# A change to a kernel

A Trainium2 kernel in raw Bass. Each change is traced through the code before it is run; then its result is given, and at the end why.

## The inputs

From the reference program:

~~~python
D_MODEL = 1024
BATCH = 1
SEQ = 512
DEPTH = 2
DEC_BATCH = 8
DEC_SEQ = 4
PAST_LEN = 4096
PAGE_SIZE = 128
D_MIX = 2 * D_MODEL
D_CONV = D_MIX // 2
D_SSD = D_MIX - D_CONV
SSD_HEAD_DIM = 64
SSD_HEADS = D_SSD // SSD_HEAD_DIM
SSD_GROUPS = 2
SSD_HEADS_PER_GROUP = SSD_HEADS // SSD_GROUPS
SSD_STATE = 128
SSD_CONV = 4
SSD_CHUNK = 128
SHORT_CONV = 3
D_XBC = D_SSD + 2 * SSD_GROUPS * SSD_STATE
D_IN_PROJ = 3 * D_CONV + D_SSD + D_XBC + SSD_HEADS
D_FF = 2816
N_EXPERTS = 8
TOP_K = 2
D_FF_EXPERT = D_FF // TOP_K
N_DENSE = (DEPTH + 1) // 2
N_MOE = DEPTH // 2
EPS = 1e-6
kernel_name = 'hymba_style_shortconv_ssd_hybrid_step'
~~~

The reference program's inputs, by name, type and shape:

~~~text
x_prompt: float32 [1, 512, 1024]
x_sample: float32 [8, 4, 1024]
c_prompt: float32 [1, 1024]
c_sample: float32 [8, 1024]
state_conva: float32 [2, 8, 2, 1024]
state_convb: float32 [2, 8, 3, 1536]
state_ssm: float32 [2, 8, 16, 64, 128]
ada_w: float32 [2, 1024, 6144]
ada_b: float32 [2, 6144]
norm_pre_mix: float32 [2, 1024]
norm_post_mix: float32 [2, 1024]
norm_pre_ffn: float32 [2, 1024]
norm_post_ffn: float32 [2, 1024]
w_in: float32 [2, 1024, 5648]
w_out: float32 [2, 2048, 1024]
conva_w: float32 [2, 3, 1024]
convb_w: float32 [2, 4, 1536]
convb_b: float32 [2, 1536]
dt_bias: float32 [2, 16]
a_log: float32 [2, 16]
d_skip: float32 [2, 16]
ssd_norm: float32 [2, 1024]
ffd_w_gate: float32 [1, 1024, 2816]
ffd_w_up: float32 [1, 1024, 2816]
ffd_w_down: float32 [1, 2816, 1024]
moe_router: float32 [1, 1024, 8]
moe_w_gate: float32 [1, 8, 1024, 1408]
moe_w_up: float32 [1, 8, 1024, 1408]
moe_w_down: float32 [1, 8, 1408, 1024]
~~~

## The kernel

This version passes the check below. Parts that the changes do not touch are left out, as marked.

~~~python
from contextlib import ExitStack
import numpy as np
import concourse.bass as bass
from concourse import mybir
ALU = mybir.AluOpType
ACT = mybir.ActivationFunctionType
F32 = mybir.dt.float32
F32R = mybir.dt.float32r
AX_X = mybir.AxisListType.X
P = 128
D = 1024
KT = D // P
SEQ = 512
NB, TS = 8, 4
NS = NB * TS
T = SEQ + NS
HALF = T // 2
DEPTH = 2
HEADS, HD, NST = 16, 64, 128
GROUPS = 2
GH = HEADS // GROUPS
GT = KT // GROUPS
CH = 128
NCH = SEQ // CH
XBC = 12
# ... lines 26 to 29 left out
MAXU = (2 * T + NE * (CAP - 1)) // CAP
SLAB = KT * P
SLABMAX = FT * P
EPS = 1e-6
# ... lines 34 to 36 left out
SUP, ADA_FIRST, ADA_RING = 4, KT, 4
SUPT = 4 * SUP
EARLY, GAP = 0, 3
def columns(*fields):
    at, out = 0, {}
    for name, n in fields:
        out[name] = (at, at + n)
        at += n
# ... lines 45 to 52 stand in the diff
LAYER_PAIRS = (N_XBC + N_MIX + 2 * KT) // 2 + NEXP[0] * EP
RAWS, RING = 3, 4
RAW_COLS, RING_COLS = 4 * SLAB, 4 * 4 * P
HALF_CHUNK, D0, D1, REST = 5, 6, 7, 8
LOADS = (0, 1, 2, 3, 4, HALF_CHUNK, REST, D0, D1)
BUFFER = {0: 0, 1: 1, 2: 2, 3: 0, 4: 1, HALF_CHUNK: RAWS, REST: 2, D0: 0, D1: 1}
# ... lines 59 to 69 left out
GROUPS_OF = group_table()
# ... lines 71 to 82 left out
        self.sem, self.engine, self.base, self.n = sem, engine, 0, 0
    def step(self, ins):
        ins.then_inc(self.sem, 1)
        self.n += 1
# ... lines 87 to 96 left out
def hybrid_decoder(nc, xT, cT, pack, const, count, w_router, s_conva, s_convb, s_ssm, w_ada, w_xbc, w_mix, w_out, w_gu0, w_dn0, w_gu1,
                   w_dn1, yT, o_ap, o_bp, o_sp, o_as, o_bs, o_ss):
# ... lines 99 to 104 stand in the diff
        def sem(name):
            return ctx.enter_context(nc.semaphore(name))
        with ExitStack() as over_pairs:
            wlr = sb("wlr", [P, RING, RING_COLS], F32R, over_pairs)
        raw = sb("raw", [P, 2, SLABMAX])
# ... lines 110 to 113 left out
        tables = sb("tables", [P, 2 * SLAB])
        cst = sb("cst", [P, NCONST])
        par = sb("par", [P, DEPTH, NPACK])
# ... lines 117 to 125 left out
        h_hi = sb("h_hi", [P, KT, T], F32R)
        h_lo = sb("h_lo", [P, KT, T], F32R)
        xreg = sb("xreg", [P, KT * T])
        wreg = sb("wreg", [P, 6480])
        with ExitStack() as first_mods:
            adaw0 = sb("adaw0", [P, ADA_FIRST, SUP * 512], F32, first_mods)
        with ExitStack() as other_mods:
            sb("beside_narrow", [P, 2 * KT * HEADS], F32, other_mods)
            adaw = sb("adaw", [P, ADA_RING, SUP * 512], F32, other_mods)
        with ExitStack() as mixer:
# ... lines 136 to 142 stand in the diff
        with ExitStack() as experts:
# ... lines 144 to 173 left out
        ps = ctx.enter_context(nc.psum_tensor("ps", [P, 8, 512], F32))
        def con(name):
            a, b = CONST[name]
            return cst[:, a:b]
        def prm(layer, name):
            a, b = PACK[name]
            return par[:, layer, a:b]
        def view(buf, at, *shape):
            v = buf[:, at:at + int(np.prod(shape))]
            if len(shape) == 2:
                v = v.rearrange("p (a b) -> p a b", a=shape[0])
            if len(shape) == 3:
                v = v.rearrange("p (a b c) -> p a b c", a=shape[0], b=shape[1])
            return v
# ... lines 188 to 191 left out
        def over(v, n):
            return v.unsqueeze(len(v.shape)).broadcast_to([*v.shape, n])
        ident, tri, ones = con("ident"), con("tri"), con("ones").to_broadcast([P, P])
        x = view(xreg, 0, KT, T)
        xs = mix[:, 0:KT, :]
        z = mix[:, XBC:XBC + KT, :]
        B0, C0 = KT, KT + GROUPS
# ... lines 199 to 202 left out
        E = view(xreg, 0, GH, CH)
        Ce = view(xreg, 1024, GH, CH)
        S = view(xreg, 2048, GROUPS, GH * HD)
        xdt = view(xreg, 3072, GH * HD)
        xe = view(xreg, 3584, GH * HD)
        Bt = view(xreg, 4096, NST)
# ... lines 209 to 240 stand in the diff
        sp_l = view(wreg, 4371, 5, HEADS)
        sp_r = view(wreg, 4451, 5, HEADS)
        nar_t = gc_s
# ... lines 244 to 283 left out
        raw_landed = [sem("raw_landed0"), sem("raw_landed1")]
        hi_split = sem("hi_split")
        lo_split = sem("lo_split")
# ... lines 287 to 290 left out
        ada_out = sem("ada_out")
        cond_ready = sem("cond_ready")
        sq_ready, stat_done, rstd_ready = sem("sq_ready"), sem("stat_done"), sem("rstd_ready")
        smp_ready, t_ready, hhi_ready, h_ready = sem("smp_ready"), sem("t_ready"), sem("hhi_ready"), sem("h_ready")
        x_ready = sem("x_ready")
        act_steps, dve_steps = sem("act_steps"), sem("dve_steps")
        narhi_ready, nar_ready, nar_done, nar_taken = (sem("narhi_ready"), sem("nar_ready"), sem("nar_done"),
                                                       sem("nar_taken"))
# ... lines 299 to 307 stand in the diff
        seq_in = [sem("seq_in0"), sem("seq_in1")]
# ... lines 309 to 312 left out
        windows_out, state_out, x_back, spill_out = (sem("windows_out"),
                                                                 sem("state_out"), sem("x_back"), sem("spill_out"))
        hidhi_ready, hid_ready = sem("hidhi_ready"), sem("hid_ready")
        logits_done, router_x, router_e = sem("logits_done"), sem("router_x"), sem("router_e")
        y_out, staged, units_free = sem("y_out"), sem("staged"), sem("units_free")
# ... lines 318 to 322 left out
        fetch_now, load_now = sem("fetch_now"), sem("load_now")
# ... lines 324 to 336 left out
        FIRST, USES = [], []
        pair = 0
        for L in range(DEPTH):
# ... lines 340 to 361 left out
        def _(sp):
            sp.dma_start(cond[:, :, :].rearrange("p k b -> p (k b)"), cT).then_inc(params_in, 16)
            sp.dma_start(cst[:, :], const).then_inc(params_in, 16)
# ... lines 365 to 380 stand in the diff
                    with sp.Fori(0, FT) as j:
                        load_pair(u * EP + j + first["exp"], lambda s: w_gu0[e, j * 2 + s], SLAB)
                    with sp.Fori(0, N_DOWN // 2) as j:
# ... lines 384 to 430 left out
        def _(pool):
# ... lines 432 to 439 left out
            for L in range(DEPTH):
# ... lines 441 to 451 left out
                pool.wait_ge(h_ready, (2 * L + 1) * KT)
                for g in range(GROUPS):
                    pool.dma_start(S0[:, g, :], s_ssm[L, 0, g]).then_inc(seq_in[g], 16)
# ... lines 455 to 467 stand in the diff
                    for g in range(GROUPS):
                        pool.wait_ge(seq_new, i * 2 + (g + 1 + 2 * NB * L))
                        pool.dma_start(o_ss[L, i, g], S0[:, g, :]).then_inc(seq_out[g], 16)
                    for g in range(GROUPS):
                        pool.wait_ge(seq_out[g], i * 16 + (16 + 16 * NB * L))
                        pool.dma_start(S0[:, g, :], s_ssm[L, (i + 1) % NB, g]).then_inc(seq_in[g], 16)
                pool.wait_ge(ya_ready, KT * (L + 1))
                pool.wait_ge(units_free, (KT + 1) * (L + 1))
                pool.dma_start(o_sp[L], xreg[:, 2048:3072]).then_inc(state_out, 16)
# ... lines 477 to 533 left out
        def _(act):
# ... lines 535 to 576 left out
            for L in range(DEPTH):
                first = FIRST[L]
# ... lines 579 to 581 left out
                    nc.scalar.activation(sq[:, k, :], x[:, k, :], ACT.Square).then_inc(sq_ready, 1)
# ... lines 583 to 589 stand in the diff
                nc.scalar.activation(sp_l, sp_t, ACT.Ln).then_inc(dt_e, 1)
                load_silu()
                with act.Fori(0, N_XBC // 2) as i:
                    for s in range(2):
                        t = i * 2 + s
                        used(i + first["xbc"], s)
                        act.wait_ge(conv_done, t + (1 + (XBC + KT) * L))
                        nc.scalar.copy(halves(ub[:, 3:3 + T]), bank(s)).then_inc(taken[s], 1)
# ... lines 598 to 620 stand in the diff
                    act.wait_ge(taken[0], mB + 2)
                    nc.scalar.copy(ya_hi[:, i, :], ya_f).then_inc(yahi_ready, 1)
                    hi(mB + 1, 0, SLAB)
                    used(mB, 1)
                    nc.scalar.copy(halves(mix[:, i + XBC, :]), bank(1)).then_inc(taken[1], 1)
                    hi(mB + 1, 1, SLAB)
                act.wait_ge(taken[1], first["outA"] + 1)
                load_silu()
                with act.Fori(0, KT) as k:
                    nc.scalar.activation(mix[:, k + XBC, :], mix[:, k + XBC, :], ACT.Silu).then_inc(gz_ready, 1)
# ... lines 631 to 795 left out
        def _(dve):
# ... lines 797 to 805 left out
            def link(ins):
                st.step(ins)
                st.settle()
# ... lines 809 to 903 left out
            for L in range(DEPTH):
                first = FIRST[L]
                dve.wait_ge(ada_out, 3 * L + 1)
# ... lines 907 to 909 left out
                dve.wait_ge(h_ready, (2 * L + 1) * KT)
                narrow_take(L, 0)
                link(v.memset(ub[:, 0:3], 0.0))
                link(v.memset(sp_x, 0.0))
                dve.wait_ge(dt_done, L + 1)
# ... lines 915 to 921 stand in the diff
                dve.wait_ge(dt_x, 2 * L + 2)
# ... lines 923 to 925 left out
                link(v.tensor_tensor(sp_e, sp_e, sp_r, ALU.mult))
# ... lines 927 to 936 stand in the diff
                        outer = st.enter(i, 2 * 9)
                        for s in range(2):
# ... lines 939 to 941 left out
                            convolve(prm(L, "convb"), 4, t, usb, nbp, prm(L, "convb_b")[:, bass.ds(t, 1)],
                                     lambda: dve.wait_ge(xbc_ready, t + (XBC * L + 1)))
# ... lines 944 to 999 stand in the diff
                    used(mA, 1)
                    dve.wait_ge(taken[0], mA + 2)
                    v.tensor_tensor(halves(ub[:, 3:3 + T]), bank(1), halves(gc_s), ALU.mult).then_inc(taken[1], 1)
                    dve.wait_ge(taken[1], mA + 2)
# ... lines 1004 to 1006 left out
                    dve.wait_ge(conv_done, i + (XBC + 2 + (XBC + KT) * L))
# ... lines 1008 to 1011 left out
                    lo(mB + 1, 0, SLAB)
# ... lines 1013 to 1019 stand in the diff
                    Sg = S[:, i % 2, :].rearrange("p (h d) -> p h d", h=GH)
                    link(v.tensor_tensor(Sg, Sg, over(dec[:, c, bass.ds(h0, GH)], HD), ALU.mult))
                    st.step(v.tensor_tensor(S[:, i % 2, :], S[:, i % 2, :], ps[:, 6, :], ALU.add))
                    for j in range(GT):
                        y = mix[:, (i % 2) * GT + j, bass.ds(c * CH, CH)]
                        ins = v.scalar_tensor_tensor(y, y, prm(L, "d_skip")[:, bass.ds((i % 2) * GT + j, 1)],
                                                     ps[:, 7, j * CH:(j + 1) * CH], ALU.mult, ALU.add)
                        if j < GT - 1:
                            st.step(ins)
                    ins.then_inc(units_free, 1)
# ... lines 1030 to 1041 stand in the diff
                dve.wait_ge(gy_ready, KT * (L + 1))
                for s in range(2):
# ... lines 1044 to 1046 left out
                for k in range(KT + 1):
                    if k < KT:
                        dve.wait_ge(rstd_ready, NORMS * L + GATE + 1 + k // GT)
# ... lines 1050 to 1277 left out
        def _(pe):
            mm = nc.tensor.matmul
            def slab(m, s, kt, a_hi, a_lo, tile=None):
                pe.wait_ge(hi_split, m * 2 + (s + 1))
                pe.wait_ge(taken[s], m + 1)
                n = 0
                for k in range(kt):
                    if tile:
                        pe.wait_ge(tile[0], tile[1] + k + 1)
                    for a in (a_hi, a_lo):
                        for half in range(2):
                            mm(ps[:, 2 * s + half, 0:HALF], whi[:, s, k * P:(k + 1) * P],
                               a[:, k, half * HALF:(half + 1) * HALF], start=(n < 2), stop=False)
                            n += 1
                pe.wait_ge(lo_split, m * 2 + (s + 1 + PRIME))
                for k in range(kt):
                    for half in range(2):
                        ins = mm(ps[:, 2 * s + half, 0:HALF], wlo[:, s, k * P:(k + 1) * P],
                                 a_hi[:, k, half * HALF:(half + 1) * HALF], start=False, stop=(k == kt - 1))
                ins.then_inc(slabs_used, 1)
# ... lines 1298 to 1308 left out
            def sums_of(L, idx, src, ks, base):
                to = sums(idx)
                for n, k in enumerate(ks):
                    pe.wait_ge(sq_ready, 5 * KT * L + base + n + 1)
                    for half in range(2):
                        ins = mm(to[:, half, :], ones, src(k)[:, half * HALF:(half + 1) * HALF], start=(n == 0),
                                 stop=(n == len(ks) - 1))
                ins.then_inc(stat_done, 1)
            def by_token(L, nth, to):
# ... lines 1318 to 1320 left out
                for k in range(KT):
                    pe.wait_ge(h_ready, (2 * L + nth) * KT + k + 1)
                    for m, (w, a) in enumerate(((nar_hi, h_hi), (nar_hi, h_lo), (nar_lo, h_hi))):
                        for half in range(2):
                            ins = mm(ps[0:n, 4 + half, 0:HALF], w[:, n * k:n * (k + 1)],
                                     a[:, k, half * HALF:(half + 1) * HALF], start=(k + m == 0),
# ... lines 1327 to 1338 stand in the diff
            for L in range(DEPTH):
                first = FIRST[L]
# ... lines 1341 to 1343 left out
                for i in range(N_XBC // 2):
                    for s in range(2):
# ... lines 1346 to 1416 stand in the diff
                for s in range(2):
                    slab(first["outA"] + 1, s, KT, ya_hi, ya_lo)
# ... lines 1419 to 1532 left out
                for i, c in enumerate(LAST_ORDER):
                    pe.wait_ge(y_normed_v if i % 2 else y_normed, i // 2 + 1)
                    for k in range(KT):
                        if (i, k) == (1, KT - 1):
                            pe.wait_ge(smp_taken, 1)
                        ins = turn_y(c, k)
                        if c == NCH - 1 or (c == NCH and k == KT - 1):
                            ins.then_inc(y_turned, 1)
def kernel(**inputs):
# ... lines 1542 to 1544 left out
    def tiles(w):
# ... lines 1546 to 1548 left out
        return np.ascontiguousarray(np.moveaxis(w, (d + 2, d + 1, d, d + 3), (d, d + 1, d + 2, d + 3))).reshape(
            *lead, n // P, P, k)
# ... lines 1551 to 1556 stand in the diff
    w_dt0 = a["w_in"].shape[-1] - HEADS
    for L in range(DEPTH):
        cols = [by_feature(a["ada_b"][L]), by_feature(a["norm_pre_mix"][L]), by_feature(a["norm_post_mix"][L]),
                by_feature(a["norm_pre_ffn"][L]), by_feature(a["norm_post_ffn"][L]),
                np.moveaxis(by_feature(a["conva_w"][L]), 2, 1), np.moveaxis(by_feature(a["convb_w"][L]), 2, 1),
# ... lines 1562 to 1574 stand in the diff
    c = KT
# ... lines 1576 to 1624 left out
~~~

## The check

Each version is built for the chip and then run in the instruction-level simulator with its race detector on. The run must end, and the outputs must be finite and agree with the reference within bounds. A version can fail by a data race, a semaphore race, a deadlock, NaN or inf, wrong values, a read of memory that it has not written, or a refusal by the build. The simulator fills memory that was never written with NaN and refuses most reads of bytes that still belong to an earlier tile.

## Change 1, to the kernel above

~~~diff
--- before.py
+++ after.py
@@ -45,8 +45,10 @@
     return out, at
 PACK, NPACK = columns(("ada_b", MODS), ("pre_mix", KT), ("post_mix", KT), ("pre_ffn", KT), ("post_ffn", KT),
                       ("conva", 3 * KT), ("convb", 4 * XBC), ("convb_b", XBC), ("ssd_norm", KT), ("d_skip", KT),
-                      ("w_dt", KT * HEADS), ("dt_bias", HEADS), ("a_log", HEADS))
-CONST, NCONST = columns(("tri", P), ("ident", P), ("ones", 1), ("tri_seq", NS), ("same_seq", NS), ("in_seq", NB),
+                      ("w_dt", KT * HEADS), ("dt_bias", HEADS), ("dt_bias_s", GH), ("a_log", HEADS), ("a_log_s", GH))
+NGS = GROUPS * NS
+CONST, NCONST = columns(("tri", P), ("ident", P), ("ones", 1), ("tri_seq", NGS), ("same_seq", NGS), ("in_seq", GROUPS * NB),
+                        ("of_seq", NB), ("tri_any", NS), ("same_group", NGS),
                         ("eps", 1), ("before", NE * NE))
 N_XBC, N_MIX, N_GU, N_DOWN = XBC, 4 * KT, 2 * FT, KT
 EP = (N_GU + N_DOWN) // 2
@@ -99,6 +101,7 @@
     x_spill = nc.dram_tensor("x_spill", [P, KT * T], F32).ap()
     h_rows = nc.dram_tensor("h_rows", [T, D], F32).ap()
     y_rows = nc.dram_tensor("y_rows", [MAXU + 1, CAP, D], F32).ap()
+    cum_rows = nc.dram_tensor("cum_rows", [DEPTH, KT, GH * CH], F32).ap()
     with ExitStack() as ctx:
         def sb(name, shape, dt=F32, where=ctx):
             return where.enter_context(nc.sbuf_tensor(name, shape, dt))
@@ -136,7 +139,6 @@
             ya_hi = sb("ya_hi", [P, KT, T], F32R, mixer)
             ya_lo = sb("ya_lo", [P, KT, T], F32R, mixer)
             mix = sb("mix", [P, XBC + KT, T], F32, mixer)
-            usa = sb("usa", [P, KT, NB, 2 + TS], F32, mixer)
         with ExitStack() as narrow:
             nar_hi = sb("nar_hi", [P, KT * HEADS], F32R, narrow)
             nar_lo = sb("nar_lo", [P, KT * HEADS], F32R, narrow)
@@ -209,32 +211,33 @@
         cbm = view(xreg, 4224, CH)
         x_st = [raw[:, j // 2, SLAB + CH * (j % 2):SLAB + CH * (j % 2 + 1)] for j in range(GT)]
         B_st = raw[:, 0, SLAB + 2 * CH:SLAB + 3 * CH]
-        dA_st = raw[:, 1, SLAB + 2 * CH:SLAB + 2 * CH + GH]
-        yt = view(xreg, 0, KT, NS)
-        E_s = view(xreg, 0, HEADS, NS)
-        xdt_s = view(xreg, 1024, D)
-        cbm_s = view(xreg, 4224, GROUPS, NS)
+        E_s = view(tables, SUPT * 32, GH, NS)
+        xdt_s = view(tables, SUPT * 32 + GH * NS, GH * HD)
+        cbm_s = view(xreg, 4224, NS)
         S0 = view(wreg, 0, GROUPS, GH * HD)
-        xe_s = view(wreg, 1024, D)
-        Bt_s = view(wreg, 2048, 2 * NST)
-        Bm = view(wreg, 2304, 2 * NST)
-        ecum_s = view(wreg, 2560, HEADS, NS)
-        yo_s = view(wreg, 3072, KT, NS)
+        xe_s = view(wreg, 1024, GH * HD)
+        dA_t = view(wreg, 1536, GH, NS)
+        Bt_s = view(wreg, 2048, NST)
+        Bm = view(wreg, 2304, NST)
+        cumT = view(wreg, 2560, CH)
+        ecum_s = view(wreg, 2688, GH)
+        yo_s = view(wreg, 2816, GH * HD)
         yd_s = view(wreg, 3328, KT, NS)
         ub = view(wreg, 3584, 3 + T)
         acc = view(wreg, 4131, T)
         gc_s = view(wreg, 4675, T)
         ya_f = view(wreg, 5219, T)
+        usa = view(tables, SUPT * 32 + GH * NS + GH * HD, KT, NB * (2 + TS)).rearrange("p k (b t) -> p k b t", b=NB)
         dt_t = view(wreg, 5763, 5, HEADS)
         dA = view(wreg, 5843, 5, HEADS)
         cum = view(wreg, 5923, 5, HEADS)
         wend = view(wreg, 6003, 5, HEADS)
         dec = view(wreg, 6083, NCH, HEADS)
-        dec_s = view(wreg, 6147, NB, HEADS)
-        dA_s = view(wreg, 6275, NB, HEADS)
+        dec_s = view(wreg, 6147, GROUPS * NB, GH)
+        dA_s = view(wreg, 6275, GROUPS * NB, GH)
         nap = view(wreg, 6403, KT, 2)
         nbp = view(wreg, 6419, XBC, 3)
-        expA = view(wreg, 6455, HEADS)
+        expA = view(wreg, 6455, HEADS + GH)
         sp_x = view(wreg, 4131, 5, HEADS)
         sp_e = view(wreg, 4211, 5, HEADS)
         sp_t = view(wreg, 4291, 5, HEADS)
@@ -299,9 +302,11 @@
         dt_done, dt_x, dt_e, dA_ready = sem("dt_done"), sem("dt_x"), sem("dt_e"), sem("dA_ready")
         conv_done, xbc_ready = sem("conv_done"), sem("xbc_ready")
         yahi_ready, ya_ready = sem("yahi_ready"), sem("ya_ready")
-        cum_done, cum_x, cum_e, cum_ready = sem("cum_done"), sem("cum_x"), sem("cum_e"), sem("cum_ready")
-        smp_pe, smp_seg, smp_act, smp_G, smp_y, smp_done = (sem("smp_pe"), sem("smp_seg"), sem("smp_act"),
-                                                            sem("smp_G"), sem("smp_y"), sem("smp_done"))
+        cum_done, cum_x, cum_e = sem("cum_done"), sem("cum_x"), sem("cum_e")
+        cumT_ready, cum_out, cum_in = sem("cumT_ready"), sem("cum_out"), sem("cum_in")
+        smp_pe, smp_seg, smp_act, smp_G, smp_y = (sem("smp_pe"), sem("smp_seg"), sem("smp_act"), sem("smp_G"),
+                                                  sem("smp_y"))
+        yo_ready, yo_turned = sem("yo_ready"), sem("yo_turned")
         chunk_pe, chunk_seg, chunk_act, chunk_G, chunk_Ce = (sem("chunk_pe"), sem("chunk_seg"), sem("chunk_act"),
                                                              sem("chunk_G"), sem("chunk_Ce"))
         chunk_y, seq_pe, seq_new = sem("chunk_y"), sem("seq_pe"), sem("seq_new")
@@ -365,16 +370,32 @@
             sp.dma_start(par[:, :, :].rearrange("p l n -> p (l n)"), pack).then_inc(params_in, 16)
             sp.dma_start(router[:, :], w_router).then_inc(params_in, 16)
             sp.dma_start(xreg[:, :], xT).then_inc(x_in, 16)
+            def load_slab(m, s, src, cols):
+                sp.wait_ge(lo_split, m * 2 + s + 1)
+                sp.dma_start(raw[:, s, 0:cols], src).then_inc(raw_landed[s], 16)
             def load_pair(m, src, cols):
                 for s in range(2):
-                    sp.wait_ge(lo_split, m * 2 + s + 1)
-                    sp.dma_start(raw[:, s, 0:cols], src(s)).then_inc(raw_landed[s], 16)
+                    load_slab(m, s, src(s), cols)
             for L in range(DEPTH):
                 first = FIRST[L]
                 with sp.Fori(0, N_XBC // 2) as i:
                     load_pair(i + first["xbc"], lambda s: w_xbc[L, i * 2 + s], SLAB)
-                with sp.Fori(0, N_MIX // 2) as i:
-                    load_pair(i + first["mix"], lambda s: w_mix[L, i * 2 + s], SLAB)
+                sp.wait_ge(cumT_ready, L + 1)
+                sp.dma_start(cum_rows[L].rearrange("i (h t) -> (i h) t", h=GH), cumT[0:NCH * HEADS]).then_inc(cum_out, 16)
+                sp.wait_ge(h_ready, (2 * L + 1) * KT)
+                if L:
+                    sp.wait_ge(spill_out, 16 * L)
+                sp.wait_ge(cum_out, 16 * (L + 1))
+                with sp.Fori(0, KT) as i:
+                    mA, mB = i * 2 + first["mix"], i * 2 + (first["mix"] + 1)
+                    for s in range(2):
+                        load_slab(mA, s, w_mix[L, i * 4 + s], SLAB)
+                    load_slab(mB, 0, w_mix[L, i * 4 + 2], SLAB)
+                    sp.wait_ge(chunk_y, i + (KT * L + 1))
+                    sp.sem_inc(load_now, 1)
+                    sp.dma_start(E.rearrange("p h t -> p (h t)"), cum_rows[L, i].unsqueeze(0).broadcast_to([P, GH * CH])
+                                 ).then_inc(cum_in, 16)
+                    load_slab(mB, 1, w_mix[L, i * 4 + 3], SLAB)
                 with sp.Fori(0, KT) as i:
                     load_pair(i + first["outA"], lambda s: w_out[L, i * 2 + s], SLAB)
                 def expert(u, e):
@@ -455,13 +476,11 @@
                 ada_load(3 * L + 1, range(ADA_RING, KT))
                 ada_load(3 * L + 2, range(KT))
                 pool.wait_ge(xbc_ready, XBC * (L + 1) + 1)
-                pool.wait_ge(dA_ready, L + 1)
                 with pool.Fori(0, KT) as i:
                     pool.wait_ge(chunk_pe, i + (KT * L + 1))
                     for j in range(GT):
                         nc.gpsimd.tensor_copy(x_st[j], mix[:, (i % 2) * GT + j, bass.ds((i // 2) * CH, CH)])
-                    nc.gpsimd.tensor_copy(B_st, mix[:, i % 2 + B0, bass.ds((i // 2) * CH, CH)])
-                    nc.gpsimd.tensor_copy(dA_st, dA[:, i // 2, bass.ds((i % 2) * GH, GH)]).then_inc(staged, 1)
+                    nc.gpsimd.tensor_copy(B_st, mix[:, i % 2 + B0, bass.ds((i // 2) * CH, CH)]).then_inc(staged, 1)
                     pool.wait_ge(chunk_act, i * 2 + (1 + 2 * KT * L))
                     nc.gpsimd.tensor_tensor(Ce, Ce, mix[:, i % 2 + C0, bass.ds((i // 2) * CH, CH)].unsqueeze(
                         1).broadcast_to([P, GH, CH]), ALU.mult).then_inc(chunk_Ce, 1)
@@ -583,7 +602,8 @@
                 make_rstd(NORMS * L + PRE_MIX, D, rstd)
                 modulate(L, 0, 0)
                 act.wait_ge(dt_x, 2 * L + 1)
-                st.step(nc.scalar.activation(expA, prm(L, "a_log"), ACT.Exp))
+                a_logs = par[:, L, PACK["a_log"][0]:PACK["a_log_s"][1]]
+                st.step(nc.scalar.activation(expA, a_logs, ACT.Exp))
                 st.settle()
                 nc.scalar.activation(sp_e, sp_e, ACT.Exp).then_inc(dt_e, 1)
                 act.wait_ge(dt_x, 2 * L + 2)
@@ -598,23 +618,21 @@
                         hi(i + (first["xbc"] + 1), s, SLAB)
                         act.wait_ge(conv_done, t + (2 + (XBC + KT) * L))
                         nc.scalar.activation(mix[:, t, :], acc, ACT.Silu).then_inc(xbc_ready, 1)
-                act.wait_ge(cum_done, L + 1)
                 act.wait_ge(cum_x, L + 1)
                 st.step(nc.scalar.activation(dec, ps[:, 7, 64:128].rearrange("p (c h) -> p c h", c=NCH), ACT.Exp))
-                st.step(nc.scalar.activation(dec_s, ps[:, 7, 160:288].rearrange("p (c h) -> p c h", c=NB), ACT.Exp))
+                st.step(nc.scalar.activation(dec_s, ps[:, 7, 160:288].rearrange("p (c h) -> p c h", h=GH), ACT.Exp))
                 nc.scalar.activation(wend, wend, ACT.Exp).then_inc(cum_e, 1)
                 act.wait_ge(smp_seg, L + 1)
-                nc.scalar.activation(ecum_s, ps[:, 7, :].rearrange("p (h t) -> p h t", h=HEADS), ACT.Exp
-                                     ).then_inc(smp_act, 1)
-                nc.scalar.activation(E_s[0:NS], E_s[0:NS], ACT.Exp).then_inc(smp_act, 1)
+                nc.scalar.activation(E_s[0:NGS], E_s[0:NGS], ACT.Exp).then_inc(smp_act, 1)
+                nc.scalar.activation(ecum_s[0:NGS], cum[0:NGS, NCH, 0:GH], ACT.Exp).then_inc(smp_act, 1)
                 with act.Fori(0, KT) as i:
                     mA, mB = i * 2 + first["mix"], i * 2 + (first["mix"] + 1)
                     used(mA, 0)
                     nc.scalar.copy(halves(gc_s), bank(0)).then_inc(taken[0], 1)
                     hi(mB, 0, SLAB)
+                    act.wait_ge(cum_in, i * 16 + (16 + 16 * KT * L))
+                    nc.scalar.activation(Ce, E, ACT.Exp).then_inc(chunk_act, 1)
                     act.wait_ge(chunk_seg, i + (KT * L + 1))
-                    nc.scalar.activation(Ce, ps[:, 4:6, :].rearrange("p a (h t) -> p (a h) t", h=4), ACT.Exp
-                                         ).then_inc(chunk_act, 1)
                     nc.scalar.activation(E, E, ACT.Exp).then_inc(chunk_act, 1)
                     used(mA, 1)
                     hi(mB, 1, SLAB)
@@ -915,7 +933,7 @@
                 bias = prm(L, "dt_bias").unsqueeze(1).broadcast_to([P, NCH, HEADS])
                 st.step(v.tensor_tensor(sp_x[:, 0:NCH, :], ps[:, 5, 0:64].rearrange("p (c h) -> p c h", c=NCH), bias,
                                         ALU.add))
-                link(v.tensor_tensor(sp_x[0:NS, NCH, :], ps[0:NS, 5, 64:80], prm(L, "dt_bias")[0:NS], ALU.add))
+                link(v.tensor_tensor(sp_x[0:NGS, NCH, 0:GH], ps[0:NGS, 5, 64:64 + GH], prm(L, "dt_bias_s")[0:NGS], ALU.add))
                 v.scalar_tensor_tensor(sp_e, sp_x, -1.0, sp_x, ALU.mult, ALU.min).then_inc(dt_x, 1)
                 dve.wait_ge(dt_e, 2 * L + 1)
                 v.tensor_scalar(sp_t, sp_e, 1.0, None, ALU.add).then_inc(dt_x, 1)
@@ -927,10 +945,17 @@
                 dve.wait_ge(dt_e, 2 * L + 2)
                 link(v.tensor_tensor(sp_e, sp_e, sp_l, ALU.add))
                 link(v.scalar_tensor_tensor(dt_t, sp_x, 0.0, sp_e, ALU.max, ALU.add))
-                link(v.scalar_tensor_tensor(dA, dt_t, -1.0, expA.unsqueeze(1).broadcast_to([P, 5, HEADS]), ALU.mult,
-                                            ALU.mult))
-                v.tensor_tensor(dA_s[0:NS], dA[0:NS, NCH:NCH + 1, :].broadcast_to([NS, NB, HEADS]),
-                                over(con("in_seq")[0:NS], HEADS), ALU.mult).then_inc(dA_ready, 1)
+                st.step(v.scalar_tensor_tensor(dA[:, 0:NCH, :], dt_t[:, 0:NCH, :], -1.0,
+                                               expA[:, 0:HEADS].unsqueeze(1).broadcast_to([P, NCH, HEADS]), ALU.mult,
+                                               ALU.mult))
+                link(v.scalar_tensor_tensor(dA[0:NGS, NCH, 0:GH], dt_t[0:NGS, NCH, 0:GH], -1.0, expA[0:NGS, HEADS:HEADS + GH],
+                                            ALU.mult, ALU.mult))
+                dA_one = dA[0:NGS, NCH, 0:GH]
+                st.step(v.tensor_tensor(dA_t[0:NGS], over(dA_one, NS),
+                                        con("tri_any")[0:NGS].unsqueeze(1).broadcast_to([NGS, GH, NS]), ALU.mult))
+                link(v.tensor_tensor(dA_s[0:NGS], dA_one.unsqueeze(1).broadcast_to([NGS, GROUPS * NB, GH]),
+                                     over(con("in_seq")[0:NGS], GH), ALU.mult))
+                dve.sem_inc(dA_ready, 1)
                 dve.wait_ge(windows_in, 2 * (L + 1))
                 for part in range(2):
                     with dve.Fori(0, N_XBC // 4) as i:
@@ -944,56 +969,58 @@
                             lo(m + 1, s, SLAB)
                     st.leave(outer, N_XBC // 4)
                     ada_take(3 * L + 1 + part)
+                    if part == 0:
+                        link(v.memset(wend, 0.0))
+                        dve.wait_ge(cum_done, L + 1)
+                        v.tensor_copy(cumT[0:NCH * HEADS], ps[0:NCH * HEADS, 7, 288:288 + CH]).then_inc(cumT_ready, 1)
+                        st.step(v.tensor_copy(cum[:, 0:NCH, :], ps[:, 7, 0:64].rearrange("p (c h) -> p c h", c=NCH)))
+                        link(v.tensor_copy(cum[0:NGS, NCH, 0:GH], ps[0:NGS, 7, 128:128 + GH]))
+                        st.step(v.tensor_tensor(wend[:, 0:NCH, :], ps[:, 7, 64:128].rearrange("p (c h) -> p c h", c=NCH),
+                                                cum[:, 0:NCH, :], ALU.subtract))
+                        v.tensor_tensor(wend[0:NGS, NCH, 0:GH], ps[0:NGS, 7, 136:136 + GH], cum[0:NGS, NCH, 0:GH],
+                                        ALU.subtract).then_inc(cum_x, 1)
+                        link(v.tensor_tensor(E_s[0:NGS], ps[0:NGS, 5, 0:GH * NS].rearrange("p (h t) -> p h t", h=GH),
+                                             over(cum[0:NGS, NCH, 0:GH], NS), ALU.subtract))
+                        v.tensor_scalar(E_s[0:NGS], E_s[0:NGS], 0.0, None, ALU.min).then_inc(smp_seg, 1)
                 if L:
                     dve.wait_ge(spill_out, 16 * L)
-                link(v.memset(wend, 0.0))
-                dve.wait_ge(cum_done, L + 1)
-                st.step(v.tensor_copy(cum[:, 0:NCH, :], ps[:, 7, 0:64].rearrange("p (c h) -> p c h", c=NCH)))
-                link(v.tensor_copy(cum[0:NS, NCH, :], ps[0:NS, 7, 128:144]))
-                st.step(v.tensor_tensor(wend[:, 0:NCH, :], ps[:, 7, 64:128].rearrange("p (c h) -> p c h", c=NCH),
-                                        cum[:, 0:NCH, :], ALU.subtract))
-                v.tensor_tensor(wend[0:NS, NCH, :], ps[0:NS, 7, 144:160], cum[0:NS, NCH, :], ALU.subtract
-                                ).then_inc(cum_x, 1)
+                st.step(v.memset(yo_s[0:NGS], 0.0))
+                v.memset(S, 0.0).then_inc(units_free, 1)
+                dve.wait_ge(units_free, (KT + 1) * L + 1)
                 dve.wait_ge(cum_e, L + 1)
                 link(v.tensor_tensor(wend, wend, dt_t, ALU.mult))
                 dve.wait_ge(smp_pe, L + 1)
-                st.step(v.tensor_copy(Bt_s[0:NS], ps[0:NS, 6, 0:256]))
-                st.step(v.tensor_tensor(cbm_s[0:NS], ps[0:NS, 6, 256:320].rearrange("p (g t) -> p g t", g=GROUPS),
-                                        con("tri_seq")[0:NS].unsqueeze(1).broadcast_to([NS, GROUPS, NS]), ALU.mult))
-                xT_s = ps[0:NS, 4:6, :].rearrange("p a (h d) -> p (a h) d", d=HD)
-                st.step(v.tensor_tensor(xdt_s[0:NS].rearrange("p (h d) -> p h d", h=HEADS), xT_s,
-                                        over(dt_t[0:NS, NCH, :], HD), ALU.mult))
-                st.step(v.tensor_tensor(xe_s[0:NS].rearrange("p (h d) -> p h d", h=HEADS), xT_s,
-                                        over(wend[0:NS, NCH, :], HD), ALU.mult))
-                link(v.tensor_tensor(E_s[0:NS], ps[0:NS, 7, :].rearrange("p (h t) -> p h t", h=HEADS),
-                                     over(cum[0:NS, NCH, :], NS), ALU.subtract))
-                v.tensor_scalar(E_s[0:NS], E_s[0:NS], 0.0, None, ALU.min).then_inc(smp_seg, 1)
+                xT_s = ps[0:NGS, 5, :].rearrange("p (h d) -> p h d", d=HD)
+                st.step(v.tensor_tensor(xdt_s[0:NGS].rearrange("p (h d) -> p h d", d=HD), xT_s,
+                                        over(dt_t[0:NGS, NCH, 0:GH], HD), ALU.mult))
+                st.step(v.tensor_tensor(xe_s[0:NGS].rearrange("p (h d) -> p h d", d=HD), xT_s,
+                                        over(wend[0:NGS, NCH, 0:GH], HD), ALU.mult))
+                st.step(v.tensor_copy(Bt_s[0:NGS], ps[0:NGS, 7, 256:256 + NST]))
+                link(v.tensor_tensor(cbm_s[0:NGS], ps[0:NGS, 7, 384:384 + NS], con("tri_any")[0:NGS], ALU.mult))
                 dve.wait_ge(smp_act, 2 * (L + 1))
-                Eg = E_s[0:NS].rearrange("p (g h) t -> p g h t", g=GROUPS)
-                v.tensor_tensor(Eg, Eg, cbm_s[0:NS].unsqueeze(2).broadcast_to([NS, GROUPS, GH, NS]), ALU.mult
+                v.tensor_tensor(E_s[0:NGS], E_s[0:NGS], cbm_s[0:NGS].unsqueeze(1).broadcast_to([NGS, GH, NS]), ALU.mult
                                 ).then_inc(smp_G, 1)
                 dve.wait_ge(smp_y, L + 1)
-                st.step(v.tensor_copy(yd_s, ps[:, 6, 0:KT * NS].rearrange("p (k t) -> p k t", k=KT)))
-                v.memset(S, 0.0).then_inc(units_free, 1)
-                dve.wait_ge(units_free, (KT + 1) * L + 1)
+                st.step(v.tensor_copy(yd_s[:, 0:GT, :], ps[:, 5, 0:GT * NS].rearrange("p (k t) -> p k t", k=GT)))
+                link(v.tensor_copy(yd_s[:, GT:KT, :], ps[:, 7, 256:256 + GT * NS].rearrange("p (k t) -> p k t", k=GT)))
                 with dve.Fori(0, KT) as i:
                     outer = st.enter(i, 7 + 7 + 2 + 2 + 3)
                     c, h0 = i // 2, (i % 2) * GH
                     mA, mB = i * 2 + first["mix"], i * 2 + (first["mix"] + 1)
                     lo(mB, 0, SLAB)
                     dve.wait_ge(chunk_pe, i + (KT * L + 2))
-                    st.step(v.tensor_scalar(Bm[0:NS], Bt_s[0:NS], con("in_seq")[0:NS, bass.ds(i, 1)], None, ALU.mult))
+                    now = con("of_seq")[0:NGS, bass.ds(i, 1)]
+                    st.step(v.tensor_scalar(Bm[0:NGS], Bt_s[0:NGS], now, None, ALU.mult))
                     st.step(v.tensor_copy(Bt, ps[:, 7, 0:NST]))
-                    st.step(v.tensor_copy(yo_s[:, :, bass.ds(i * TS, TS)],
-                                          ps[:, 7, 256:288].rearrange("p (k t) -> p k t", k=KT)))
+                    st.step(v.scalar_tensor_tensor(yo_s[0:NGS], ps[0:NGS, 4, :], now, yo_s[0:NGS], ALU.mult, ALU.add))
                     st.step(v.tensor_tensor(cbm, ps[:, 7, NST:2 * NST], tri, ALU.mult))
                     xT_c = ps[:, 6, :].rearrange("p (h d) -> p h d", h=GH)
                     st.step(v.tensor_tensor(xdt.rearrange("p (h d) -> p h d", h=GH), xT_c,
                                             over(dt_t[:, c, bass.ds(h0, GH)], HD), ALU.mult))
                     st.step(v.tensor_tensor(xe.rearrange("p (h d) -> p h d", h=GH), xT_c,
                                             over(wend[:, c, bass.ds(h0, GH)], HD), ALU.mult))
-                    link(v.tensor_tensor(E, ps[:, 4:6, :].rearrange("p a (h t) -> p (a h) t", h=4),
-                                         over(cum[:, c, bass.ds(h0, GH)], CH), ALU.subtract))
+                    dve.wait_ge(chunk_act, i * 2 + (1 + 2 * KT * L))
+                    link(v.tensor_tensor(E, E, over(cum[:, c, bass.ds(h0, GH)], CH), ALU.subtract))
                     v.tensor_scalar(E, E, 0.0, None, ALU.min).then_inc(chunk_seg, 1)
                     dve.wait_ge(chunk_act, i * 2 + (2 + 2 * KT * L))
                     v.tensor_tensor(E, E, cbm.unsqueeze(1).broadcast_to([P, GH, CH]), ALU.mult).then_inc(chunk_G, 1)
@@ -1013,7 +1040,7 @@
                     dve.wait_ge(seq_pe, i + (KT * L + 1))
                     for g in range(GROUPS):
                         S0g = S0[:, g, :].rearrange("p (h d) -> p h d", h=GH)
-                        st.step(v.tensor_tensor(S0g, S0g, over(dec_s[:, i, g * GH:(g + 1) * GH], HD), ALU.mult))
+                        st.step(v.tensor_tensor(S0g, S0g, over(dec_s[:, i + g * NB, :], HD), ALU.mult))
                     st.settle()
                     for g in range(GROUPS):
                         v.tensor_tensor(S0[:, g, :], S0[:, g, :], ps[:, 4 + g, :], ALU.add).then_inc(seq_new, 1)
@@ -1030,12 +1057,15 @@
                     lo(mB + 1, 1, SLAB)
                 st.leave(outer, KT)
                 dve.wait_ge(units_free, (KT + 1) * (L + 1))
-                ec = ecum_s.rearrange("p (k a) t -> p k a t", a=2)
-                st.step(v.tensor_tensor(yt[0:HD], yo_s[0:HD], ec[0:HD, :, 0, :], ALU.mult))
-                st.step(v.tensor_tensor(yt[HD:P], yo_s[HD:P], ec[HD:P, :, 1, :], ALU.mult))
+                v.tensor_tensor(yo_s[0:NGS].rearrange("p (h d) -> p h d", d=HD),
+                                yo_s[0:NGS].rearrange("p (h d) -> p h d", d=HD), over(ecum_s[0:NGS], HD), ALU.mult
+                                ).then_inc(yo_ready, 1)
                 link(v.tensor_tensor(xs[:, :, SEQ:T], xs[:, :, SEQ:T], over(prm(L, "d_skip"), NS), ALU.mult))
-                link(v.tensor_tensor(yt, yt, yd_s, ALU.add))
-                link(v.tensor_tensor(xs[:, :, SEQ:T], xs[:, :, SEQ:T], yt, ALU.add))
+                link(v.tensor_tensor(xs[:, :, SEQ:T], xs[:, :, SEQ:T], yd_s, ALU.add))
+                dve.wait_ge(yo_turned, L + 1)
+                xs_g = xs[:, :, SEQ:T].rearrange("p (g j) t -> p g j t", g=GROUPS)
+                link(v.tensor_tensor(xs_g, xs_g, ps[:, 6, 0:KT * NS].rearrange("p (j g t) -> p g j t", j=GT, g=GROUPS),
+                                     ALU.add))
                 with dve.Fori(0, KT) as k:
                     dve.wait_ge(gz_ready, k + (KT * L + 1))
                     v.tensor_tensor(mix[:, k, :], mix[:, k, :], mix[:, k + XBC, :], ALU.mult).then_inc(gy_ready, 1)
@@ -1327,12 +1357,17 @@
                                      stop=(k == KT - 1 and m == 2))
                 ins.then_inc(nar_done, 1)
                 pe.wait_ge(nar_taken, count)
-                for c in range(NCH + 1):
-                    rows = CH if c < NCH else NS
-                    ins = mm(to[0:rows, n * c:n * (c + 1)], nar_t[0:n, c * CH:c * CH + rows], ident[0:n, 0:n],
+                for c in range(NCH):
+                    mm(to[:, n * c:n * (c + 1)], nar_t[0:n, c * CH:(c + 1) * CH], ident[0:n, 0:n], start=True, stop=True)
+                if nth:
+                    return mm(to[0:NS, n * NCH:n * (NCH + 1)], nar_t[0:n, SEQ:T], ident[0:n, 0:n], start=True, stop=True)
+                for g in range(GROUPS):
+                    ins = mm(to[g * NS:(g + 1) * NS, n * NCH:n * NCH + GH], nar_t[0:n, SEQ:T], ident[0:n, g * GH:(g + 1) * GH],
                              start=True, stop=True)
                 return ins
             pe.sem_inc(slabs_used, PRIME)
+            pe.sem_inc(chunk_pe, 1)
+            pe.sem_inc(chunk_y, 1)
             pe.wait_ge(cond_ready, 1)
             sums_of(0, PRE_MIX, lambda k: sq[:, k, :], range(KT), SQ[PRE_MIX])
             ada_pieces(EARLY, range(KT))
@@ -1346,71 +1381,85 @@
                         slab(i + first["xbc"], s, KT, h_hi, h_lo)
                         at = (i % 3) * 3 + 2 * s
                         ada_pieces(3 * L + 1 + i // 3, range(at, min(at + 2 - s, KT)))
-                pe.wait_ge(dA_ready, L + 1)
-                dA_p = dA[:, 0:NCH, :].rearrange("p c h -> p (c h)")
-                mm(ps[:, 7, 0:64], tri, dA_p, start=True, stop=True)
-                mm(ps[:, 7, 64:128], ones, dA_p, start=True, stop=True)
-                mm(ps[0:NS, 7, 128:144], con("tri_seq")[0:NS], dA[0:NS, NCH, :], start=True, stop=True)
-                mm(ps[0:NS, 7, 144:160], con("same_seq")[0:NS], dA[0:NS, NCH, :], start=True, stop=True)
-                mm(ps[:, 7, 160:288], con("ones")[0:NS].to_broadcast([NS, P]), dA_s[0:NS].rearrange("p b h -> p (b h)"), start=True, stop=True
-                   ).then_inc(cum_done, 1)
-                pe.wait_ge(xbc_ready, XBC * (L + 1) + 1)
-                pe.wait_ge(cum_e, L + 1)
-                pe.wait_ge(ada_out, 3 * L + 3)
-                for k in range(KT):
-                    nc.tensor.transpose(ps[0:NS, 4 + k // GT, (k % GT) * P:(k % GT + 1) * P], mix[:, k, SEQ:T], ident)
+                    if i == 0:
+                        pe.wait_ge(dA_ready, L + 1)
+                        dA_p = dA[:, 0:NCH, :].rearrange("p c h -> p (c h)")
+                        mm(ps[:, 7, 0:64], tri, dA_p, start=True, stop=True)
+                        mm(ps[:, 7, 64:128], ones, dA_p, start=True, stop=True)
+                        mm(ps[0:NGS, 7, 128:128 + GH], con("tri_seq")[0:NGS], dA[0:NGS, NCH, 0:GH], start=True, stop=True)
+                        mm(ps[0:NGS, 7, 136:136 + GH], con("same_seq")[0:NGS], dA[0:NGS, NCH, 0:GH], start=True, stop=True)
+                        mm(ps[:, 7, 160:288], con("ones")[0:NGS].to_broadcast([NGS, P]), dA_s[0:NGS].rearrange("p b h -> p (b h)"),
+                           start=True, stop=True)
+                        mm(ps[0:NCH * HEADS, 7, 288:288 + CH], dA_p, tri, start=True, stop=True)
+                        mm(ps[0:NGS, 5, 0:GH * NS], con("same_group")[0:NGS], dA_t[0:NGS].rearrange("p h t -> p (h t)"),
+                           start=True, stop=True).then_inc(cum_done, 1)
+                def sample_rows():
+                    pe.wait_ge(xbc_ready, XBC * (L + 1) + 1)
+                    pe.wait_ge(cum_e, L + 1)
+                    pe.wait_ge(cumT_ready, L + 1)
+                    pe.wait_ge(smp_seg, L + 1)
+                    pe.wait_ge(ada_out, 3 * L + 3)
+                    for k in range(KT):
+                        g = k // GT
+                        mm(ps[g * NS:(g + 1) * NS, 5, (k % GT) * P:(k % GT + 1) * P], mix[:, k, SEQ:T], ident, start=True, stop=True)
+                    for g in range(GROUPS):
+                        mm(ps[g * NS:(g + 1) * NS, 7, 256:256 + P], mix[:, B0 + g, SEQ:T], ident, start=True, stop=True)
+                    for g in range(GROUPS):
+                        ins = mm(ps[g * NS:(g + 1) * NS, 7, 384:384 + NS], mix[:, B0 + g, SEQ:T], mix[:, C0 + g, SEQ:T],
+                                 start=True, stop=True)
+                    ins.then_inc(smp_pe, 1)
+                def sample_y():
+                    pe.wait_ge(smp_G, L + 1)
+                    for h in range(GH):
+                        for g in range(GROUPS):
+                            a, at = HD * (h % 2), (h // 2) * NS + (256 if g else 0)
+                            ins = mm(ps[a:a + HD, 7 if g else 5, at:at + NS], xdt_s[g * NS:(g + 1) * NS, h * HD:(h + 1) * HD],
+                                     E_s[g * NS:(g + 1) * NS, h, :], start=True, stop=True)
+                    ins.then_inc(smp_y, 1)
+                def mix_unit(c, g, first_unit):
+                    i = c * 2 + g
+                    mA, mB = i * 2 + first["mix"], i * 2 + (first["mix"] + 1)
+                    slab(mA, 0, KT, h_hi, h_lo)
+                    if first_unit:
+                        sample_rows()
+                    pe.wait_ge(staged, i + (KT * L + 1))
+                    pe.wait_ge(units_free, i + ((KT + 1) * L + 1))
+                    for j in range(GT):
+                        nc.tensor.transpose(ps[:, 6, j * P:(j + 1) * P], x_st[j], ident)
+                    nc.tensor.transpose(ps[:, 7, 0:NST], B_st, ident)
+                    for gg in range(GROUPS):
+                        pe.wait_ge(seq_in[gg], i * 16 + (16 + 16 * (NB + 1) * L))
+                    for gg in range(GROUPS):
+                        mm(ps[gg * NS:(gg + 1) * NS, 4, :], mix[:, C0 + gg, SEQ:T], S0[:, gg, :], start=True, stop=True)
+                    mm(ps[:, 7, NST:2 * NST], B_st, mix[:, C0 + g, bass.ds(c * CH, CH)], start=True, stop=True
+                       ).then_inc(chunk_pe, 1)
+                    if first_unit:
+                        sample_y()
+                    slab(mA, 1, KT, h_hi, h_lo)
+                    slab(mB, 0, KT, h_hi, h_lo)
+                    pe.wait_ge(chunk_G, i + (KT * L + 1))
+                    pe.wait_ge(chunk_Ce, i + (KT * L + 1))
+                    for j in range(GT):
+                        for what in range(2):
+                            for odd in range(2):
+                                h, a = 2 * j + odd, HD * odd
+                                w, m = ((xdt[:, h * HD:(h + 1) * HD], E), (S[:, g, h * HD:(h + 1) * HD], Ce))[what]
+                                mm(ps[a:a + HD, 7, j * CH:(j + 1) * CH], w, m[:, h, :], start=(what == 0), stop=(what == 1))
+                    mm(ps[:, 6, :], Bt, xe, start=True, stop=True).then_inc(chunk_y, 1)
+                    for gg in range(GROUPS):
+                        ins = mm(ps[:, 4 + gg, :], Bm[gg * NS:(gg + 1) * NS], xe_s[gg * NS:(gg + 1) * NS], start=True, stop=True)
+                    ins.then_inc(seq_pe, 1)
+                    slab(mB, 1, KT, h_hi, h_lo)
                 for g in range(GROUPS):
-                    nc.tensor.transpose(ps[0:NS, 6, g * P:(g + 1) * P], mix[:, B0 + g, SEQ:T], ident)
-                for g in range(GROUPS):
-                    mm(ps[0:NS, 6, 256 + NS * g:256 + NS * (g + 1)], mix[:, B0 + g, SEQ:T], mix[:, C0 + g, SEQ:T],
-                       start=True, stop=True)
-                for h in range(HEADS):
-                    ins = mm(ps[:, 7, NS * h:NS * (h + 1)], dA[0:NS, NCH, h:h + 1].to_broadcast([NS, P]),
-                             con("tri_seq")[0:NS], start=True, stop=True)
-                ins.then_inc(smp_pe, 1)
-                pe.wait_ge(smp_G, L + 1)
-                for h in range(HEADS):
-                    a = HD * (h % 2)
-                    ins = mm(ps[a:a + HD, 6, (h // 2) * NS:(h // 2 + 1) * NS], xdt_s[0:NS, h * HD:(h + 1) * HD],
-                             E_s[0:NS, h, :], start=True, stop=True)
-                ins.then_inc(smp_y, 1)
-                if L == 0:
-                    pe.sem_inc(chunk_pe, 1)
-                with pe.Fori(0, NCH) as c:
+                    mix_unit(0, g, g == 0)
+                with pe.Fori(1, NCH) as c:
                     for g in range(GROUPS):
-                        i = c * 2 + g
-                        mA, mB = i * 2 + first["mix"], i * 2 + (first["mix"] + 1)
-                        slab(mA, 0, KT, h_hi, h_lo)
-                        pe.wait_ge(staged, i + (KT * L + 1))
-                        pe.wait_ge(units_free, i + ((KT + 1) * L + 1))
-                        for j in range(GT):
-                            nc.tensor.transpose(ps[:, 6, j * P:(j + 1) * P], x_st[j], ident)
-                        nc.tensor.transpose(ps[:, 7, 0:NST], B_st, ident)
-                        for gg in range(GROUPS):
-                            pe.wait_ge(seq_in[gg], i * 16 + (16 + 16 * (NB + 1) * L))
-                        for k in range(KT):
-                            mm(ps[:, 7, 256 + TS * k:256 + TS * (k + 1)], S0[:, k // GT, (k % GT) * P:(k % GT + 1) * P],
-                               mix[:, C0 + k // GT, bass.ds(i * TS + SEQ, TS)], start=True, stop=True)
-                        mm(ps[:, 7, NST:2 * NST], B_st, mix[:, C0 + g, bass.ds(c * CH, CH)], start=True, stop=True)
-                        for h in range(GH):
-                            ins = mm(ps[:, 4 + h // 4, (h % 4) * CH:(h % 4 + 1) * CH],
-                                     dA_st[:, h:h + 1].to_broadcast([P, P]), tri, start=True, stop=True)
-                        ins.then_inc(chunk_pe, 1)
-                        slab(mA, 1, KT, h_hi, h_lo)
-                        slab(mB, 0, KT, h_hi, h_lo)
-                        pe.wait_ge(chunk_G, i + (KT * L + 1))
-                        pe.wait_ge(chunk_Ce, i + (KT * L + 1))
-                        for h in range(GH):
-                            a = HD * (h % 2)
-                            to = ps[a:a + HD, 7, (h // 2) * CH:(h // 2 + 1) * CH]
-                            mm(to, xdt[:, h * HD:(h + 1) * HD], E[:, h, :], start=True, stop=False)
-                            mm(to, S[:, g, h * HD:(h + 1) * HD], Ce[:, h, :], start=False, stop=True)
-                        mm(ps[:, 6, :], Bt, xe, start=True, stop=True).then_inc(chunk_y, 1)
-                        for gg in range(GROUPS):
-                            ins = mm(ps[:, 4 + gg, :], Bm[0:NS, gg * NST:(gg + 1) * NST],
-                                     xe_s[0:NS, gg * GH * HD:(gg + 1) * GH * HD], start=True, stop=True)
-                        ins.then_inc(seq_pe, 1)
-                        slab(mB, 1, KT, h_hi, h_lo)
+                        mix_unit(c, g, False)
+                pe.wait_ge(yo_ready, L + 1)
+                for j in range(GT):
+                    ins = nc.tensor.transpose(ps[:, 6, j * NGS:(j + 1) * NGS], yo_s[0:NGS, j * P:(j + 1) * P],
+                                              ident[0:NGS, 0:NGS])
+                ins.then_inc(yo_turned, 1)
                 pe.wait_ge(ya_ready, KT * (L + 1))
                 for s in range(2):
                     slab(first["outA"], s, KT, ya_hi, ya_lo)
@@ -1551,6 +1600,8 @@
     def by_feature(v):
         v = v.reshape(*v.shape[:-1], v.shape[-1] // P, P)
         return np.ascontiguousarray(np.moveaxis(v, (-1, -2), (0, 1)))
+    def by_group(v):
+        return np.tile(np.repeat(v.reshape(GROUPS, GH), NS, axis=0), (P // NGS, 1))
     xall = np.concatenate([a["x_prompt"].reshape(SEQ, D), a["x_sample"].reshape(NS, D)])
     call = np.concatenate([a["c_prompt"], a["c_sample"], np.zeros((32 - NM, D), np.float32)])
     pack = []
@@ -1562,13 +1613,15 @@
                 by_feature(a["convb_b"][L]), by_feature(a["ssd_norm"][L]),
                 by_feature(np.broadcast_to(a["d_skip"][L][:, None], (HEADS, HD)).reshape(-1)),
                 a["w_in"][L][:, w_dt0:].reshape(KT, P, HEADS).transpose(1, 0, 2),
-                np.broadcast_to(a["dt_bias"][L], (P, HEADS)), np.broadcast_to(a["a_log"][L], (P, HEADS))]
+                np.broadcast_to(a["dt_bias"][L], (P, HEADS)), by_group(a["dt_bias"][L]),
+                np.broadcast_to(a["a_log"][L], (P, HEADS)), by_group(a["a_log"][L])]
         pack += [c.reshape(P, -1) for c in cols]
     s, q = np.arange(P)[:, None], np.arange(P)[None, :]
-    s2, q2 = s, np.arange(NS)[None, :]
+    q2, qg = np.arange(NS)[None, :], np.arange(NGS)[None, :]
     e2 = np.arange(NE)
-    const = [(s <= q), (s == q), np.ones((P, 1)), (s2 // TS == q2 // TS) & (s2 <= q2), (s2 // TS == q2 // TS),
-             (s // TS == np.arange(NB)[None, :]), np.full((P, 1), EPS),
+    const = [(s <= q), (s == q), np.ones((P, 1)), (s // TS == qg // TS) & (s <= qg), (s // TS == qg // TS),
+             (s // TS == np.arange(GROUPS * NB)[None, :]), (s % NS // TS == np.arange(NB)[None, :]),
+             (s % NS // TS == q2 // TS) & (s % NS <= q2), (s // NS == qg // NS), np.full((P, 1), EPS),
              np.broadcast_to((e2[None, :] < e2[:, None]).reshape(1, -1), (P, NE * NE))]
     count = np.ascontiguousarray(np.broadcast_to(np.arange(CAP, dtype=np.float32), (P, CAP)))
     w_in = tiles(a["w_in"][:, :, :w_dt0])
~~~

### Trace

1. The hunks in order.
 - Layout tables: `dt_bias_s`, `a_log_s`, wider masks, `NGS` = 64.
 - DRAM `cum_rows`; `usa` leaves the mixer scope.
 - Views: `E_s`, `xdt_s`, `usa` in `tables`; `dA_t`, `cumT`, `yo_s` and others in `wreg`.
 - Semaphores: `cumT_ready`, `cum_out`, `cum_in`, `yo_ready`, `yo_turned` added; `cum_ready`, `smp_done` removed.
 - SP: writes `cumT` out, broadcasts rows into `E`, increments `load_now`.
 - Pool: no `dA_st`, no `dA_ready` wait.
 - ACT: `Ce` from `E`, `ecum_s` from `cum`.
 - DVE: sample rows on 64 partitions, cum block after part 0, `units_free` released earlier, new tail.
 - PE: cum at i == 0 (banks 5, 7), `sample_rows`, `sample_y`, `mix_unit`, final transposes in bank 6.
 - Host: `by_group` and the masks.

2. Space and overlaps. `SUPT*32` = 512. `E_s` is 512..768, `xdt_s` 768..1280, `usa` 1280..1664, inside the 2048 of `tables`. Other users of `tables` are left out. In `wreg`: `xe_s` 1024..1536, `dA_t` 1536..1792, `Bt_s` 2048..2176, `Bm` 2304..2432, `cumT` 2560..2688, `ecum_s` 2688..2696, `yo_s` 2816..3328, `yd_s` 3328..3584, where `ub` begins. `expA` is 6455..6479 of 6480. `dec_s` ends at 6275, where `dA_s` begins. No overlap.

3. Are the grouped rows right? Row g*32+t holds group g. `by_token` writes rows g*32 with `ident[0:n, g*GH:(g+1)*GH]`, so heads 8g..8g+7 arrive. `by_group` repeats 32 rows per group, tiled by 2. `in_seq` has 16 columns, so `dec_s[:, i + g*NB, :]` names group g, sequence i. `same_group` summed over `dA_t` gives the cumulative sum of token t; pairs from different sequences are removed by `tri_any` in `cbm_s`. The values agree.

4. Is anything unwritten read? `sp_x` is memset, so all of `dt_t` is finite. `wend` is memset before its partial writes. `cum[.., NCH, ..]` is read only on 0:64, 0:8, written by `link(v.tensor_copy(cum[0:NGS, NCH, 0:GH], ...))`. `yo_s` is memset before accumulation. Closed.

5. `cumT` rows are c*16+h. With i = 2c+g that is i*8+h%8, which is `"i (h t) -> (i h) t"`. The write out waits for `cumT_ready`; the reads follow `cum_out` 16(L+1). Layer 1 rewrites `cumT` only after DVE has passed `chunk_act`, behind `cum_in`, behind SP's `cum_out` wait. Ordered.

6. Does the broadcast overwrite `E` in use? SP waits `chunk_y >= i + 8L + 1`, primed by 1. Unit 0 needs 1; unit 3 needs 4, so units 0..2 are done; unit 7 needs 8. The E matmuls precede `chunk_y` on PE, and TensorE completes in order. For x in `xreg`, SP waits `h_ready` and, for L = 1, `spill_out`. ACT reads after `cum_in`; DVE edits E after `chunk_act`. Closed. Any old `chunk_y` waiter, and any `load_now` waiter, is in lines left out.

7. Is there a cycle through SP? Before waiting for unit i-1's `chunk_y`, SP loads mA(i) twice and mB(i) slot 0. The last needs `lo(mB + 1, 0)` of unit i-1, which DVE issues before its `seq_pe` wait. `load_slab(mB, 1)` needs the `lo` ending unit i-1. The E broadcast for unit i needs only PE's `chunk_y`, and neither depends on unit i's `cum_in`. In the xbc phase `cumT_ready` comes after DVE part 0, and PE's cum matmuls came at i == 0. No cycle.

8. Bank 5 after `cum_done`: DVE forms `E_s`, and `sample_rows` waits `smp_seg` before rewriting bank 5. It also waits `cumT_ready` and `cum_e` before bank 7. ACT's reads of bank 7 follow `cum_x`, after DVE's last read of that bank in this block. Whether `ada_pieces` uses bank 5 is left out.

9. What holds PE back after `sample_rows`? It ends with `ins.then_inc(smp_pe, 1)`. DVE then runs, in order, `xdt_s` and `xe_s` from bank 5, `v.tensor_copy(Bt_s[0:NGS], ps[0:NGS, 7, 256:256 + NST])` and `cbm_s` from `ps[0:NGS, 7, 384:384 + NS]`. PE's next instructions in the first unit wait `staged` 1 and `units_free` i + 9L + 1 = 1, then `seq_in`.

10. `staged` 1 needs Pool, `xbc_ready` and the primed `chunk_pe` 1; none follows those reads. `units_free` 1 comes from `v.memset(S, 0.0).then_inc(units_free, 1)`, now ahead of `dve.wait_ge(cum_e, ...)` and `dve.wait_ge(smp_pe, ...)`. The removed version had it after the `smp_y` wait and the `yd_s` copy, so PE was held. `seq_in` 16 is an early load of S0. All three can be met before DVE starts reading.

11. PE therefore issues the four bank 6 transposes and then `nc.tensor.transpose(ps[:, 7, 0:NST], B_st, ident)`, and later `mm(ps[:, 7, NST:2 * NST], ...)`. DVE may still be reading bank 7, partitions 0..63, columns 256..416. The bytes are disjoint, but bank and quadrants are the same. The Trainium skill's PSUM page says a TensorE write and a VectorE read in one bank and quadrant at once raise a collision even on disjoint columns, and must be guarded per bank. The first later guard is `pe.wait_ge(smp_G, L + 1)` in `sample_y`, after both writes.

12. Can timing avoid it? DVE first does two 512-element multiplies, at 1x on PSUM input, before reaching bank 7. PE has four small transposes before the bank 7 transpose, then two 512-column matmuls and the second bank 7 write. The windows are close, and nothing separates them. Layer 1 repeats it, with `units_free` 10 released by the same memset.

13. The remaining bank traffic: `sample_y` puts group 0 in bank 5 and group 1 in bank 7, so the two row tiles do not share a bank; the Bm products use banks 4 and 5 likewise. In unit output, even and odd heads use different quadrants, so `start=(what == 0)` of one does not clear the other. In the tail, bank 6 is rewritten after `yo_ready`, which follows the last unit's DVE reads, and is read after `yo_turned`. Step counts in the unit are still 7 before `chunk_seg`.

14. Values, waits and space close on the printed lines. The one fault is the early `units_free`, letting PE write bank 7 while DVE reads it. It overlaps no bytes, so it fails only if bank sharing is checked or the accesses overlap in time. The forecast is a PSUM bank conflict in the first mix unit of layer 0, with real doubt left for a pass.

Verdict before the run: it fails with a data race (chance of passing: 42 in 100).

### Result

The version failed with a data race.

~~~text
PsumBankConflict: PSUM bank conflict (core 0): DVE READ(ps) and the earlier PE WRITE(ps) both use PSUM bank 7, partitions 0-31, and nothing orders them: the earlier instruction is PE instruction #817 and engine DVE is only synchronized with PE instructions through #809.
Prior Instruction I-6398 :  PE Matmult out=[dt.float32@ps_set+3712:[[4096, 128], [1, 128]]] in=[dt.float32@mix_set+5440:[[10880, 128], [1, 128]], dt.float32@raw_set+1280:[[2816, 128], [1, 128]]] start_tensor_calc=True stop_tensor_calc=True tile_size=(128, 128) tile_position=(0, 0)  update:S[chunk_pe]++1
Current Instruction I-3246 : DVE TensorCopy out=[dt.float32@wreg_set+2048:[[6480, 64], [1, 128]]] in=[dt.float32@ps_set+3840:[[4096, 64], [1, 128]]]  update:S[dve_steps]++1
~~~

## Trying a fix

Steps 9 to 11 found this. PE #817 is `mm(ps[:, 7, NST:2 * NST], ...)` (offset 3712, column 128); DVE I-3246 copies `Bt_s` (offset 3840, column 256). #809 is likely the `smp_pe` matmul. PE must wait for `smp_G` before its next bank 7 write.

~~~diff
--- before.py
+++ after.py
@@ -1409,6 +1409,6 @@
                                  start=True, stop=True)
                     ins.then_inc(smp_pe, 1)
+                    pe.wait_ge(smp_G, L + 1)
                 def sample_y():
-                    pe.wait_ge(smp_G, L + 1)
                     for h in range(GH):
                         for g in range(GROUPS):
~~~

`smp_G` follows the DVE reads of `Bt_s` and `cbm_s`, so all of the first unit's writes to bank 7 come after them, in both layers. It needs `cum_e`, `smp_pe` and `smp_act`, none of which needs a later PE instruction, so no cycle arises. `sample_y` keeps its place, and the `yd_s` reads stay ahead of `chunk_G`. The counts do not change. The remaining doubt is a second fault in later units, in the tail or in layer 1, where left-out users of `tables` matter. Chance of passing: 80 in 100.

The patched version passed the check.

The run confirms that ordering PE's later bank 7 writes after `smp_G` is enough; the patched version was not run on a chip. It cures the fault, but also holds the `x_st` transposes in bank 6; a wait just above the `B_st` transpose would spare them. "must wait for `smp_G`" is too strong: an increment on the `cbm_s` product would do. "all of the first unit's writes to bank 7" leaves out those of `sample_rows`, which come first.

## Why change 1 failed

The rule is that two engines may not use one PSUM bank and quadrant without order between them; it comes from the message and the Trainium skill's PSUM page. Before the change, the release from the `S` memset came after all the sample reads of PSUM that stand ahead of the unit loop; the change puts it ahead of the `smp_pe` wait and of those that follow it, the `Bt_s` and `cbm_s` reads of bank 7 among them. That page says that colliding readers mostly get wrong data, so on a chip the result could be wrong whenever the two overlap in time (not run).

The trace in hindsight. The forecast was right. Steps 9 to 11 decided it: they listed both DVE reads and both later PE writes, and named the early release. Step 12's timing estimate was not needed, since the check asks for order. Step 7 depends on `PRIME`, whose value is left out. Step 8 left `ada_pieces` open and step 6 the other waiters on `chunk_y` and `load_now`; these parts stand unchanged in the patched version, so the check found no fault there. No second fault showed.

To carry over. When a semaphore release moves earlier in one engine's stream, list every PSUM read and write after its new place and find what now keeps the waiting engine out of that bank and quadrant, even where the columns are disjoint.
